# A change to a kernel

A Trainium2 kernel in raw Bass. Each change is traced through the code before it is run; then its result is given, and at the end why.

## The inputs

From the reference program:

~~~python
D_MODEL = 1024
BATCH = 1
SEQ = 256
DEPTH = 1
PLE_DIM = 256
D_FF = 2816
MLA_HEADS = 8
MLA_NOPE = 64
MLA_ROPE = 32
MLA_QK = MLA_NOPE + MLA_ROPE
MLA_V = 64
MLA_Q_RANK = 256
MLA_KV_RANK = 128
ROPE_THETA = 10000.0
DIFF_HEADS = 4
DIFF_QK = 64
DIFF_V = 2 * DIFF_QK
MIX_WIDTH = MLA_HEADS * MLA_V + DIFF_HEADS * DIFF_V
IN_SIZES = (MLA_Q_RANK, MLA_KV_RANK, MLA_ROPE,
            DIFF_HEADS * 2 * DIFF_QK, DIFF_HEADS * 2 * DIFF_QK, DIFF_HEADS * DIFF_V)
N_IN = sum(IN_SIZES)
IN_OFFSETS = [int(v) for v in np.cumsum(IN_SIZES)[:-1]]
Q_BLOCK = 128
EPS = 1e-6
DEPTH_2 = 2
N_EVEN = (DEPTH_2 + 1) // 2
N_ODD = DEPTH_2 // 2
HG_HEADS = 4
HG_DK = 128
HG_DV = 128
HG_WIDTH = HG_HEADS * HG_DK
HG_CHUNK = 32
CV_CH = D_MODEL - HG_HEADS * HG_DV
CV_K = 31
IN_COLS = 4 * HG_WIDTH + 2 * CV_CH
POOL_WINDOWS = (2, 4, 8, 16)
POOL_GROUPS = len(POOL_WINDOWS)
POOL_CH = D_MODEL // POOL_GROUPS
MEM_LEN = 256
XA_HEADS = 4
XA_DH = D_MODEL // XA_HEADS
LN_EPS = 1e-5
RMS_EPS = 1e-6
def setup_inputs(seed=0):
    out = dict(first_inputs(seed))
    for name, value in second_inputs(seed + 1).items():
        if name != "x":
            out[name + "_2"] = value
    return out
def setup_inputs(seed=0):
    import zlib
    import numpy as np
    out = dict(_drawn_inputs(seed))
    spreads = {}
    factors = {'g_ffn1': 5.415,
     'g_mix': 3.133,
     'g_q_lat': 8.0,
     'g_kv_lat': 8.0,
     'g_mla_q': 8.0,
     'g_mla_k': 8.0,
     'g_diff_q': 6.005,
     'g_diff_k': 6.309,
     'g_diff_sub': 5.774,
     'g_ffn2': 7.943,
     'g_ple_in': 8.0,
     'b_ple_gate': 8.0,
     'g_ple_out': 6.263,
     'lb_param_2': 6.795,
     'mem_ln_g_2': 8.0,
     'mem_ln_b_2': 5.492,
     'hg_norm_g_2': 8.0,
     'cv_b_2': 64.0,
     'cv_ln_g_2': 64.0,
     'cv_ln_b_2': 64.0,
     'pool_scale_2': 8.0}
    for name, (base, spread) in spreads.items():
        noise = np.random.default_rng([zlib.crc32(name.encode()), seed]).standard_normal(out[name].shape)
        drawn = base * np.exp(spread * noise) if base else spread * noise
        out[name] = __import__('jax').numpy.asarray(drawn.astype(out[name].dtype))
    for name, factor in factors.items():
        out[name] = (out[name] * factor).astype(out[name].dtype)
    return out
~~~

## The kernel

This version passes the check below. Parts that the changes do not touch are left out, as marked.

~~~python
import math
from contextlib import ExitStack
import numpy as np
import concourse.bass as bass
from concourse import mybir
F32 = mybir.dt.float32
F32R = mybir.dt.float32r
I32 = mybir.dt.int32
ALU = mybir.AluOpType
ACT = mybir.ActivationFunctionType
AX_X = mybir.AxisListType.X
P = 128
S = 256
D = 1024
DC = D // P
# ... lines 16 to 20 left out
HG_HEADS, HG_CHUNK = 4, 32
NCHUNK = S // HG_CHUNK
CV_CH, CV_K = 512, 31
CC = CV_CH // P
POOL_WINDOWS = (2, 4, 8, 16)
BAND = P + max(POOL_WINDOWS)
XA_HEADS = 4
ALPHA = 4 ** 0.25
LN_EPS, RMS_EPS = 1e-5, 1e-6
LAMBDA_INIT = 0.8 - 0.6 * math.exp(0.0)
SCALE_MLA = (NOPE + ROPE) ** -0.5
SCALE_DIFF = DIFF_QK ** -0.5
SCALE_XA = (D // XA_HEADS) ** -0.5
# ... lines 34 to 36 left out
BLK = TILES * P
RAW = 7
RING = 5
FFN_BLOCKS = 3 * FJ
AHEAD = 2
LATER = RAW - 4
WARM = 10
HALF = D // 2
# ... lines 45 to 56 left out
LAT = Q_RANK + KV_RANK + ROPE
# ... lines 58 to 60 left out
QK = NOPE + ROPE
OUT_K = ((0, 1), (2, 4), (5, 6), (7, 3))
AB_OUT = XA_OUT = ((0, 0), (0, 1), (1, 0), (0, 2), (0, 3), (1, 1), (1, 2), (1, 3))
LAYOUT = [("ffn1", FFN_BLOCKS), ("w_in", 12), ("kvup", 1), ("w_dv", 4), ("mem0a", 2), ("qup", 2), ("mem0c", 14),
          ("w_out", 8), ("ffn2", 4), ("ple_proj", 2), ("ffn2b", FFN_BLOCKS - 4), ("mem1a", 2), ("ple_gate", 8), ("ab_in", 20), ("ab_g", 4), ("mem1b", 4), ("ab_out", 8), ("mem1c", 2), ("xa_q0", 8), ("xa_o0", 8),
          ("ffn3", FFN_BLOCKS - AHEAD), ("mem1d", 2), ("pool", 2), ("mem1e", 6),
          ("xa_q1", 8), ("xa_o1", 8), ("ffn4", FFN_BLOCKS - AHEAD)]
FIRST = {}
COUNT = dict(LAYOUT)
NB = 0
# ... lines 71 to 77 stand in the diff
FIRST_CUT = (0, FIRST_W + HALF, FIRST_W + BLK + 2 * S, FIRST_W + BLK + 6 * S)
def first_x(c):
    return 8 + c * S + (0 if c < 2 else BLK)
def loads_of(b):
    return 16 * (b // RAW + (1 if b % RAW else 0))
# ... lines 83 to 127 left out
def pool_bands():
    t, parts = np.arange(P)[:, None], []
# ... lines 130 to 135 left out
def build(nc, x_d, first_d, mem_d, pT, prm_d, id_d, cst_d, late_d, row_d, w_d, out):
    with ExitStack() as ctx:
# ... lines 138 to 141 left out
        PB = [ctx.enter_context(nc.psum_tensor(f"bank{i}", [P, 512], F32)) for i in range(8)]
        w_raw = sb("w_raw", [P, RAW, BLK])
        w_hi = sb("w_hi", [P, RING, BLK], F32R)
        w_lo = sb("w_lo", [P, RING, BLK], F32R)
        xs = sb("xs", [P, DC, 2, S])
        x_hl = sb("x_hl", [P, DC, 2, S], F32R)
        x_hi, x_lo = x_hl[:, :, 0, :], x_hl[:, :, 1, :]
# ... lines 149 to 154 left out
        ident = sb("ident", [P, P])[:]
# ... lines 156 to 158 left out
        ones = sb("ones", [P, P])[:]
        rstd = sb("rstd", [P, S])
        rlat = sb("rlat", [P, 512])
        rv = sb("rv", [P, 512])
# ... lines 163 to 165 left out
        ARENA = 10368
# ... lines 167 to 184 left out
        hg_over, pool_over = scaled[:, 0:4], scaled[:, 4:12]
# ... lines 186 to 192 left out
        def flat(ap):
            return ap.rearrange("p a b -> p (a b)")
# ... lines 195 to 198 left out
        def region(at, *shape):
            n = 1
            for k in shape:
                n *= k
            v = arena[:, at:at + n]
            assert at + n <= ARENA
            if len(shape) == 2:
                v = v.rearrange("p (a b) -> p a b", b=shape[1])
            if len(shape) == 3:
                v = v.rearrange("p (a b c) -> p a b c", b=shape[1], c=shape[2])
            return v, at + n
        q_mla, at = region(0, 8, S)
        k_mla, at = region(at, 8, S)
        v_mla, at = region(at, 2, 512)
        dq, at = region(at, 4, S)
        dk, at = region(at, 4, S)
        dv, at = region(at, 2, 512)
        lat_n, s4 = region(at, 2, LAT)
        sq_b, _ = region(s4, 2, 512)
        lat_sqs, _ = region(s4, 2, LAT)
        sq_q, _ = region(ARENA - 8 * 2 * QK, 2, 2, 4 * QK)
        d_out, _ = region(at, 4, S)
# ... lines 221 to 233 left out
        xa_e, at = region(8 * S, 4, 2, S)
        xa_pt, at = region(at, 2, 2, S)
        ahead_raw, _ = region(at, AHEAD, BLK)
        ahead_hi = [flat(h_hi[:, 4 * k:4 * k + 4, :]) for k in range(AHEAD)]
        ahead_lo = [flat(h_lo[:, 4 * k:4 * k + 4, :]) for k in range(AHEAD)]
        sg, _ = region(0, 2, 512)
        hf, _ = region(2 * 512, 2, 512)
        diag, at = region(4 * 512, 2, P)
        p_raw, at = region(at, 2, S)
        pp, at = region(at, 8, S)
        pp_sq, at = region(at, 8, S)
        gate, at = region(at, 8, S)
        UB = S + CV_K - 1
        NG = HG_HEADS * NCHUNK
        ub, at = region(0, CC, UB)
        conv, at = region(at, CC, S)
        ag, at = region(at, CC, S)
        s0 = at
        logf, at = region(at, HG_HEADS, S)
        eb, _ = region(s0, HG_HEADS, S)
        sc, _ = region(s0, 2, 512)
# ... lines 255 to 261 stand in the diff
        hv, at = region(at, 2, 512)
# ... lines 263 to 271 stand in the diff
        xq = q_mla
        first, _ = region(18 * S, FIRST_CUT[-1])
        first_w = first[:, FIRST_W:FIRST_W + BLK]
        late, _ = region(28 * S, 4 * (BAND + P) + D)
        pool_gain = late[:, 4 * (BAND + P):]
# ... lines 277 to 280 left out
        def sems(names):
            return [sem(n) for n in names.split()]
        x_in = [sem(f"x_in{k}") for k in range(2)]
        first_in = [sem(f"first_in{k}") for k in range(3)]
        mem_in, p_in, prm_in, cst_in, out_done, ones_set = sems("mem_in p_in prm_in cst_in out_done ones_set")
        f_sg, f_h, f_t, f_hh, f_hl = sems("f_sg f_h f_t f_hh f_hl")
        xt_ready, xt_ps, ss_ready, rs_ready, dg_ready, rb_ps, rb_ready = sems(
            "xt_ready xt_ps ss_ready rs_ready dg_ready rb_ps rb_ready")
        raw_in = [sem(f"raw_in{k}") for k in range(RAW)]
        hi_ready, lo_ready, block_done, vec_chain = sems("hi_ready lo_ready block_done vec_chain")
        res_ready, xh_ready, xl_ready, y_ready, na_ready, nd_ready, xn_ready, xd_ready, over_alpha = sems(
            "res_ready xh_ready xl_ready y_ready na_ready nd_ready xn_ready xd_ready over_alpha")
        proj_sq, var_ready, lat_norm, lat_t, lat_hi, lat_lo, v_up, vup_evac, dv_evac = sems(
            "proj_sq var_ready lat_norm lat_t lat_hi lat_lo v_up vup_evac dv_evac")
        dq_sum, dq_n, dq_t, diff_evac, dk_n, dk_t = sems(
            "dq_sum dq_n dq_t diff_evac dk_n dk_t")
        f_gu, k_n, kr_n, k_t, k_evac, q_rot, q_t, q_up = sems("f_gu k_n kr_n k_t k_evac q_rot q_t q_up")
        mem_stat, mem_xn, mem_t, mem_g, mem_hi, mem_lo, mem_evac = sems("mem_stat mem_xn mem_t mem_g mem_hi mem_lo mem_evac")
        lam_prod, lam_ps, le_ready, bias_in, lb_ready = sems("lam_prod lam_ps le_ready bias_in lb_ready")
        s_ps, s_biased, s_max, s_exp, s_prob, t_ps, t_copy, o_ps = sems("s_ps s_biased s_max s_exp s_prob t_ps t_copy o_ps")
        mla_hi, mla_lo, do_sq, do_stat, do_rows, do_bc, do_n, do_hi, do_lo = sems(
            "mla_hi mla_lo do_sq do_stat do_rows do_bc do_n do_hi do_lo")
        pin_hi, pin_lo, pp_evac, pp_sqr, pp_sum, pp_stat, pp_var, gate_z, gate_sig = sems(
            "pin_hi pin_lo pp_evac pp_sqr pp_sum pp_stat pp_var gate_z gate_sig")
# ... lines 305 to 312 stand in the diff
        xq_evac, xo_hi, xo_lo, late_in, pool_w, pool_ps, pool_hi, pool_lo, zt_ps = sems(
            "xq_evac xo_hi xo_lo late_in pool_w pool_ps pool_hi pool_lo zt_ps")
        ahead_in, ahead_h, ahead_l = sems("ahead_in ahead_h ahead_l")
        row_in, y_set = sems("row_in y_set")
        LN = {v: k for k, v in enumerate((5, 6, 7, 8, 9, 10))}
        ROOTS = (("rms", 0), "mem", ("rms", 1), "lat", ("rms", 2), ("rms", 3), "ho", "conv",
                 *((v, t) for v in LN for t in range(2)))
        ROOT = {name: k + 1 for k, name in enumerate(ROOTS)}
        FFN3, FFN4 = FIRST["ffn3"] - AHEAD, FIRST["ffn4"] - AHEAD
# ... lines 322 to 357 left out
        def half(bank, k):
            return PB[bank][:, (k % 2) * S:(k % 2) * S + S]
# ... lines 360 to 393 left out
        def _(sp):
            for k in range(4):
                if k < 3:
                    cut = slice(*FIRST_CUT[k:k + 2])
                    sp.dma_start(first[:, cut], first_d[:, cut]).then_inc(first_in[k], 16)
# ... lines 399 to 404 stand in the diff
                if b == 7:
                    sp.dma_start(ident, id_d).then_inc(prm_in, 16)
                    sp.dma_start(prm[:], prm_d).then_inc(prm_in, 16)
                if b == 8:
                    sp.dma_start(mem_tok, mem_d).then_inc(mem_in, 16)
                if b == 12:
                    sp.dma_start(cst[:], cst_d).then_inc(cst_in, 16)
                if b - LATER in AHEAD_AT:
                    l, free = AHEAD_AT[b - LATER]
                    sp.wait_ge(block_done, free)
                    for k in range(AHEAD):
                        sp.dma_start(ahead_raw[:, k, :], w_d[NB + AHEAD * l + k]).then_inc(ahead_in, 16)
                if b - LATER in (FIRST["ffn3"] + 6, FIRST["ffn4"] + 6):
                    l = 0 if b < FIRST["ffn4"] else 1
                    sp.wait_ge(t_ps, NH + XA_HEADS * (l + 1))
                    sp.dma_start(ln_rows, row_d[l]).then_inc(row_in, 16)
                if b - LATER == FIRST["ffn3"] + 8:
                    sp.wait_ge(block_done, FIRST["xa_q0"])
                    sp.dma_start(late, late_d).then_inc(late_in, 16)
                if b - RAW in WHOLE:
                    sp.wait_ge(block_done, b - RAW + 1)
                elif b > RAW:
                    sp.wait_ge(lo_ready, split_of(b - RAW))
                sp.dma_start(w_raw[:, b % RAW, :], w_d[b]).then_inc(raw_in[b % RAW], 16)
            for t in range(2):
                for h in range(2):
                    if t and h:
                        sp.wait_ge(xd_ready, 4)
                    else:
                        sp.wait_ge(xn_ready, XN[10] + DC * t + 4 * h + 4)
                    c, s = slice(4 * h, 4 * h + 4), slice(t * P, (t + 1) * P)
                    sp.dma_start(out[:, c, s], xs[:, c, 0, s]).then_inc(out_done, 16)
            sp.wait_ge(out_done, 16 * 4)
        @block.gpsimd
        def _(pool):
            nc.gpsimd.memset(ones, 1.0).then_inc(ones_set, 1)
            nc.gpsimd.memset(minus_half, -0.5).then_inc(ones_set, 1)
            pool.wait_ge(ones_set, 2)
            def root(name, y, v):
                pool.wait_ge(var_ready, ROOT[name])
                nc.gpsimd.tensor_tensor(y, v, minus_half[:, 0:y.shape[1]], ALU.pow).then_inc(rooted, 1)
# ... lines 446 to 484 left out
        def _(act):
# ... lines 486 to 496 left out
            def blk():
                behind(nb[0])
                nb[0] += 1
                return nb[0] - 1
            def done(b):
                act.wait_ge(block_done, b + 1)
            def x_hi_of(v, lo=0, hi=DC):
                for c in range(lo, hi):
# ... lines 505 to 511 left out
                    nc.scalar.activation(x_hi[:, c, :], turned_x(v, c), ACT.Copy, scale=col(GAIN[v], c)).then_inc(xh_ready, 1)
            def x_square(v, h):
                for t in range(2):
                    if v:
                        act.wait_ge(xt_ready, XT[v] + 2 * h + t + 1)
                    k = 2 * h + t
                    nc.scalar.activation(x_part(h, t, 1), x_part(h, t), ACT.Square, accum_out=sq_sum[v][:, k:k + 1]).then_inc(ss_ready, 1)
            def embedding(k):
                done(FIRST["ple_proj"] + k // 2)
                w = slice(2 * k, 2 * k + 2)
                nc.scalar.activation(flat(pp[:, w, :]), PB[PP_BANK[k]][:, :], ACT.Copy).then_inc(pp_evac, 1)
                nc.scalar.activation(flat(pp_sq[:, w, :]), PB[PP_BANK[k]][:, :], ACT.Square).then_inc(pp_sqr, 1)
# ... lines 524 to 535 left out
            def memory_hi():
                for k in range(4):
                    w = slice(2 * k, 2 * k + 2)
                    act.wait_ge(mem_g, 2 * k + 2)
                    nc.scalar.activation(m_hi[:, w, :], mem_f[:, w, :], ACT.Copy).then_inc(mem_hi, 1)
# ... lines 541 to 546 left out
            def token_ffn(f, b0):
                b1 = b0 + (2 if f == 1 else 0)
                def sig(n):
                    w = FFN_W[n]
                    if n == 5:
                        act.wait_ge(f_gu, f + 1)
                    else:
                        done((b1 if n else b0) + ffn_place("G", n, 3))
                    if n:
                        act.wait_ge(f_h, 12 * f + 2 * n)
                    elif f < 2:
                        act.wait_ge(rooted, ROOT["rms", 2 * f])
                    for t in range(2):
                        if n == 5 and t:
                            done(b1 + ffn_place("G", n, 3))
                        scale = rs_tok[2 * f][:, t:t + 1] if f < 2 else 1.0
                        nc.scalar.activation(sg[:, t, 0:w], PB[t][:, 0:w], ACT.Silu, scale=scale).then_inc(f_sg, 1)
                def hidden_hi(n):
                    for k in range(FFN_LO[n]):
                        act.wait_ge(f_t, FFN_LO_ALL * f + 2 * n + k + 1)
# ... lines 567 to 579 stand in the diff
                    behind(FIRST["ple_proj"])
                    embedding(0)
                    embedding(1)
                    behind(FIRST["ple_proj"] + 1)
                for i in range(4):
# ... lines 585 to 625 left out
            def ln_x(v, t, lo=0, hi=DC):
                s = slice(t * P, (t + 1) * P)
                for c in range(lo, hi):
# ... lines 629 to 631 left out
                    for k, (a, b) in enumerate(XH_PART):
                        if v in (6, 9) and c == b - 1:
                            act.wait_ge(xn_ready, XN[v] + DC * t + b)
                            nc.scalar.activation(x_hi[:, a:b, s], xs[:, a:b, 0, s], ACT.Copy).then_inc(xh_ready, 1)
# ... lines 636 to 646 left out
            def mem_blocks(l, lo, hi):
                for m in range(lo, hi):
                    b = nb[0]
                    kind, k, i = fill(l, m)
                    if kind == "k":
                        done(b)
                        nc.scalar.activation(k_mem[l][:, k, :], k_bank(l, k)[:, 0:S], ACT.Copy).then_inc(mem_evac, 1)
                    elif i == 3:
                        done(b)
                        for t in range(2):
                            nc.scalar.activation(v_mem[l][:, t, k * HALF:(k + 1) * HALF], v_bank(l, k)[t][:, :], ACT.Copy, scale=1.0 / ALPHA
                                                 ).then_inc(mem_evac, 1)
                    blk()
            def exponentials(n, head):
# ... lines 661 to 666 left out
                else:
                    scale = SCALE_MLA if head[0] == "mla" else SCALE_XA
# ... lines 669 to 748 left out
            for k, (a, n) in enumerate(LAT_PARTS):
                for t in range(2):
                    nc.scalar.activation(lat_sqs[:, t, a:a + n], PB[4 + t][:, a:a + n], ACT.Square,
                                         accum_out=lat_ss[:, 2 * k + t:2 * k + t + 1]).then_inc(proj_sq, 1)
# ... lines 753 to 757 left out
            for k, (a, n) in enumerate(LAT_PARTS):
                for t in range(2):
                    nc.scalar.activation(lat_n[:, t, a:a + n], PB[4 + t][:, a:a + n], ACT.Copy,
                                         scale=lat_r[:, 2 * k + t:2 * k + t + 1]).then_inc(lat_norm, 1)
# ... lines 762 to 836 left out
            for c in range(2):
                nc.scalar.activation(h_hi[:, 6 + c, :], p_raw[:, c, :], ACT.Copy).then_inc(pin_hi, 1)
# ... lines 839 to 848 left out
            act.wait_ge(block_done, FREE[4])
            for c in range(DC):
                act.wait_ge(res_ready, c + 1)
                nc.scalar.activation(x_hi[:, c, :], xs[:, c, 0, :], ACT.Copy).then_inc(xh_ready, 1)
            ends = flat(bsum).rearrange("p (g s) -> p g s", s=HG_CHUNK)[:, :, HG_CHUNK - 1:HG_CHUNK]
            for n in range(20):
                b = FIRST["ab_in"] + n
                if n < 8 and n % 2:
                    done(b)
                    nc.scalar.activation(ag[:, n // 2, :], half(4 + n % 4, 0), ACT.Sigmoid).then_inc(ag_sig, 1)
                if n == 12:
                    act.wait_ge(f_ready, HG_HEADS)
                    nc.scalar.activation(logf[:, :, :], logf[:, :, :], ACT.Ln).then_inc(logf_ready, 1)
                blk()
                if 8 <= n < 12:
# ... lines 864 to 866 left out
                    nc.scalar.activation(hk[:, h, :], half(4 + n % 4, 0), ACT.Sigmoid, scale=-1.0).then_inc(f_sig, 1)
# ... lines 868 to 871 left out
                    nc.scalar.activation(hk[:, h, :], hk[:, h, :], ACT.Copy, scale=upper[:, h:h + 1]).then_inc(k_ready, 1)
                if 12 <= n < 16:
                    done(b)
                    nc.scalar.activation(hq[:, n - 12, :], half(4 + n % 4, 0), ACT.Copy).then_inc(q_evac, 1)
                if n in (17, 19):
                    c = (n - 16) // 2
                    done(b)
                    nc.scalar.activation(hv[:, :, c * S:(c + 1) * S],
                                         PB[4 + 2 * c][:, :].rearrange("p (t n) -> p t n", n=S), ACT.Copy).then_inc(v_copy, 1)
                if n == 14:
                    act.wait_ge(b_ready, 1)
                    nc.scalar.activation(eb[:, :, :], bsum[:, :, :], ACT.Exp).then_inc(e_ready, 1)
                    nc.scalar.activation(kt[:, :, :], bsum[:, :, :], ACT.Exp, scale=-1.0).then_inc(e_ready, 1)
                    nc.scalar.activation(decay.rearrange("p (g o) -> p g o", o=1), ends, ACT.Exp
                                         ).then_inc(e_ready, 1)
            act.wait_ge(sc_ps, 1)
# ... lines 888 to 913 stand in the diff
            mem_blocks(1, 4, 5)
            def conv_norm(c):
                act.wait_ge(conv_t, c // 2 + 1)
                nc.scalar.activation(conv[:, c, :], half(4 + c // 2, c), ACT.Silu, scale=col("cv_g", c),
# ... lines 918 to 925 stand in the diff
            for c in range(CC):
                act.wait_ge(conv_ln, c + 1)
                nc.scalar.activation(x_hi[:, 4 + c, :], conv[:, c, :], ACT.Copy, scale=1.0 / ALPHA).then_inc(cy_hi, 1)
            for n in range(6):
# ... lines 930 to 943 left out
            for c in range(DC):
# ... lines 945 to 947 left out
                nc.scalar.activation(x_hi[:, c, :], pooled(c), ACT.Copy, scale=pool_over[:, c:c + 1]).then_inc(pool_hi, 1)
# ... lines 949 to 967 left out
        def _(dve):
# ... lines 969 to 974 left out
            def mark(ins):
                ins.then_inc(vec_chain, 1)
                chain[0] += 1
            def settle():
                dve.wait_ge(vec_chain, chain[0])
# ... lines 980 to 986 left out
            def blk():
                behind(nb[0])
                nb[0] += 1
                return nb[0] - 1
            def done(b):
                dve.wait_ge(block_done, b + 1)
            def low(dst, src, hi, signal):
                nc.vector.tensor_tensor(dst, src, hi.bitcast(F32), ALU.subtract).then_inc(signal, 1)
            def low_gain(dst, src, g, hi, signal):
                nc.vector.scalar_tensor_tensor(dst, src, g, hi.bitcast(F32), ALU.mult, ALU.subtract).then_inc(signal, 1)
# ... lines 997 to 1081 left out
            def lower_bounds():
# ... lines 1083 to 1087 left out
                nc.vector.tensor_scalar(upper, lower, -1.0, 1.0, ALU.mult, ALU.add).then_inc(lb_ready, 1)
# ... lines 1089 to 1100 left out
            def parameters():
                dve.wait_ge(prm_in, 32)
# ... lines 1103 to 1114 left out
            def token_ffn(f, b0):
# ... lines 1116 to 1131 left out
                        times(hf[:, t, 0:S], PB[t][:, S:2 * S], t, sg[:, t, 0:S]).then_inc(f_h, 1)
                def hidden_lo(n):
                    for k in range(FFN_LO[n]):
                        dve.wait_ge(f_hh, FFN_LO_ALL * f + 2 * n + k + 1)
                        j = 2 * k + (4 if n == 5 else 0)
# ... lines 1137 to 1143 stand in the diff
                if f == 0:
                    parameters()
                if f == 1:
                    behind(FIRST["ple_proj"])
                    behind(FIRST["ple_proj"] + 1)
# ... lines 1149 to 1178 left out
                    hidden(n)
                    behind(b1 + ffn_place("U", n, 3))
                behind(b1 + 56)
                hidden_lo(4)
                behind(b1 + 57)
# ... lines 1184 to 1191 stand in the diff
                    x_update(v, 0)
                    behind(b1 + 62)
                    behind(b1 + 63)
                    x_lo_of(v, 0, 4)
                    behind(b1 + 64)
# ... lines 1197 to 1208 left out
            def residual_rows(f):
                dve.wait_ge(row_in, 16 * (f - 1))
                dve.wait_ge(xt_ps, 12 + 4 * LN[V_IN[f]] + 4)
                parts = [(x_part(h, t, 1), [quarters(ln_rows[:, k, h * HALF:(h + 1) * HALF]) for k in range(2)])
# ... lines 1213 to 1216 left out
                for x, (_, b) in parts:
                    nc.vector.tensor_tensor(x, x, b, ALU.add).then_inc(xt_ready, 1)
# ... lines 1219 to 1231 left out
            def ln_stats(v, t):
# ... lines 1233 to 1235 left out
                nc.vector.tensor_scalar(ln_var[:, t:t + 1], ln_mv[t][:, 1:2], eps, None, ALU.add).then_inc(var_ready, 1)
            def ln_norm(v, t):
                dve.wait_ge(rooted, ROOT[v, t])
# ... lines 1239 to 1253 left out
            def mem_blocks(lo, hi):
                for m in range(lo, hi):
                    blk()
            def softmax_in(n, head):
# ... lines 1258 to 1270 left out
                else:
                    scale = SCALE_MLA if head[0] == "mla" else SCALE_XA
# ... lines 1273 to 1303 left out
            def memory_attention(l):
                n0 = NH + XA_HEADS * l
                steps = {2: "a b a", 3: "b m0", 4: "p0 b m1", 5: "p1 b", 6: "b m2 p2", 7: "b l0 l1 m3 p3 b l2 b b l3 b b"}
                ahead = 0
# ... lines 1308 to 1502 left out
            def embed(c):
                dve.wait_ge(gate_sig, c + 1)
                link(nc.vector.tensor_tensor(gate[:, c, :], gate[:, c, :], pp[:, c, :], ALU.mult))
                nc.vector.tensor_tensor(xs[:, c, 0, :], turned_x(3, c), gate[:, c, :], ALU.add).then_inc(res_ready, 1)
            for c in range(DC):
# ... lines 1508 to 1510 left out
                nc.vector.tensor_tensor(gate[:, c, :], half(GATE_BANK[c], 0), rstd[:], ALU.mult).then_inc(gate_z, 1)
# ... lines 1512 to 1522 left out
            def conv_taps(n):
                for _ in range(min(n, CC * CV_K - sum(taps))):
                    c = [c for c in range(CC) if taps[c] < CV_K and sum(taps) >= comes[c]]
                    c = min(c, key=lambda i: (i == last[0], taps[i]))
                    k, last[0] = taps[c], c
                    src, w = ub[:, c, k:k + S], col("cv_w", c * CV_K + k)
                    if k == 0:
                        dve.wait_ge(u_ready, c + 1)
                        ins = nc.vector.tensor_scalar(conv[:, c, :], src, w, col("cv_b", c), ALU.mult, ALU.add)
                    else:
                        dve.wait_ge(vec_chain, made[c])
                        ins = nc.vector.scalar_tensor_tensor(conv[:, c, :], src, w, conv[:, c, :], ALU.mult, ALU.add)
                    if k < CV_K - 1:
                        mark(ins)
                        made[c] = chain[0]
                    else:
                        ins.then_inc(conv_done, 1)
                    taps[c] += 1
            def masked_scores():
                dve.wait_ge(sc_ps, 1)
                dve.wait_ge(hk_ready, 4)
                for t in range(2):
# ... lines 1545 to 1552 stand in the diff
                    nc.vector.tensor_tensor(ub[:, n // 2, CV_K - 1:], half(3 + n % 4, 0), ag[:, n // 2, :], ALU.mult
                                            ).then_inc(u_ready, 1)
                conv_taps(ahead[n])
                if n == 12:
                    dve.wait_ge(logf_ready, 1)
                    nc.vector.tensor_tensor_scan(flat(bsum), flat(go_on), flat(logf), 0.0, ALU.mult, ALU.add).then_inc(b_ready, 1)
                if n == 15:
                    dve.wait_ge(e_ready, 2)
                    dve.wait_ge(k_ready, HG_HEADS)
                    nc.vector.tensor_tensor(kt[:, :, :], kt[:, :, :], hk[:, :, :], ALU.mult).then_inc(hk_ready, 1)
                if n == 16:
                    dve.wait_ge(q_evac, HG_HEADS)
                    nc.vector.tensor_tensor(hq[:, :, :], hq[:, :, :], eb[:, :, :], ALU.mult).then_inc(hk_ready, 1)
                if n == 17:
                    dve.wait_ge(hk_ready, 1)
                    dve.wait_ge(e_ready, 3)
                    nc.vector.tensor_tensor(flat(hk).rearrange("p (g s) -> p g s", s=HG_CHUNK),
                                            flat(kt).rearrange("p (g s) -> p g s", s=HG_CHUNK),
                                            decay.rearrange("p (g o) -> p g o", o=1).broadcast_to([P, NG, HG_CHUNK]), ALU.mult
                                            ).then_inc(hk_ready, 1)
                if n == 0:
                    blk()
                if n != 1:
# ... lines 1576 to 1582 stand in the diff
                dve.wait_ge(e_ready, 3)
                dve.wait_ge(ds_ps, (NCHUNK - 1) * (h + 1))
                mark(nc.vector.tensor_copy(state_of(h, 1), PB[0][:, 0:P]))
                for n in range(1, NCHUNK - 1):
                    settle()
                    ins = nc.vector.scalar_tensor_tensor(state_of(h, n + 1), state_of(h, n),
                                                         decay[:, h * NCHUNK + n:h * NCHUNK + n + 1],
                                                         PB[n % 4][:, n // 4 * P:n // 4 * P + P], ALU.mult, ALU.add)
                    if n < NCHUNK - 2:
                        mark(ins)
# ... lines 1593 to 1604 stand in the diff
            settle()
            for t in range(2):
# ... lines 1607 to 1633 stand in the diff
                low_gain(x_lo[:, 4 + c, :], conv[:, c, :], 1.0 / ALPHA, x_hi[:, 4 + c, :], cy_lo)
            for n in range(5):
                blk()
            ln_first(5)
            ln_stats(5, 0)
# ... lines 1639 to 1670 left out
            for c in range(4, DC):
                nc.vector.tensor_scalar(xs[:, c, 0, P:S], turned_n(10, c, 1), col("ln_g", LN_COL[10] + c),
                                        col("ln_b", LN_COL[10] + c), ALU.mult, ALU.add).then_inc(xd_ready, 1)
        @block.tensor
        def _(pe):
            nb = [0]
            def blk():
                nb[0] += 1
                return nb[0] - 1
# ... lines 1680 to 1695 left out
            def whole_chunk(b, out, x, ready):
                pe.wait_ge(raw_in[b % RAW], loads_of(b))
                for k in range(TILES):
                    ready(k)
                    ins = nc.tensor.matmul(out, w_raw[:, b % RAW, k * P:(k + 1) * P], x[:, k, 0, :], start=k == 0, stop=k == TILES - 1)
                ins.then_inc(block_done, 1)
# ... lines 1702 to 1797 left out
            def token_rows(b, outs, chunks, w, hi, lo, start, stop=False, ready=None):
                arrived(b)
                for k, c in enumerate(chunks):
                    if ready:
                        ready(c)
                    for t in range(2):
                        s, o = slice(t * P, (t + 1) * P), slice(k * w, (k + 1) * w)
                        ins = three(outs[t][:, 0:w], hi[:, c, s], lo[:, c, s], w_hi[:, slot(b), o], w_lo[:, slot(b), o],
                                    start=start and k == 0, stop=stop and k == len(chunks) - 1)
                ins.then_inc(block_done, 1)
# ... lines 1808 to 1945 left out
            def mem_blocks(l, lo, hi):
                for m in range(lo, hi):
                    b = blk()
                    kind, n, i = fill(l, m)
                    if kind == "k":
                        if l == 0 or n >= 2:
                            pe.wait_ge(mem_evac, k_evacs(l, n))
                        if l == 0 and n == 7:
                            pe.wait_ge(s_max, 10)
                        chunk(b, k_bank(l, n)[:, 0:S], m_hi, m_lo)
                        continue
                    if i == 0 and (l or n):
                        pe.wait_ge(mem_evac, 20 if l else 2)
                        if l and n:
                            pe.wait_ge(na_ready, 2 * LN[8] + 2)
                            pe.wait_ge(nd_ready, 2 * LN[8] + 2)
                    arrived(b)
                    for k in range(2):
                        for t in range(2):
                            c, q, w = 2 * i + k, slice(t * P, (t + 1) * P), slice(k * HALF, (k + 1) * HALF)
                            ins = three(v_bank(l, n)[t][:, :], m_hi[:, c, q], m_lo[:, c, q], w_hi[:, slot(b), w], w_lo[:, slot(b), w],
                                        start=i == 0 and k == 0, stop=i == 3 and k == 1)
                    ins.then_inc(block_done, 1)
# ... lines 1969 to 2209 left out
            for c in range(DC):
# ... lines 2211 to 2217 left out
                if c == 1:
# ... lines 2219 to 2221 left out
                    nc.tensor.matmul(half(5, 1), ones, flat(diag), start=True, stop=True).then_inc(rb_ps, 1)
                elif c > 1:
                    chunk(b, half(GATE_BANK[c], 0), x_hi, x_lo)
            for n in range(20):
# ... lines 2226 to 2240 left out
                elif b in WHOLE:
                    whole_chunk(b, half(4 + n % 4, 0), xs, lambda k: pe.wait_ge(res_ready, k + 1))
# ... lines 2243 to 2245 left out
            for t in range(2):
                s = slice(t * P, (t + 1) * P)
                for h in range(HG_HEADS):
                    ins = nc.tensor.matmul(PB[t][:, h * P:(h + 1) * P], kt[:, h, s], hq[:, h, s], start=True, stop=True)
            ins.then_inc(sc_ps, 1)
            pe.wait_ge(hk_ready, 4)
            for t in range(2):
# ... lines 2253 to 2262 stand in the diff
                pe.wait_ge(kend_tr, 2)
                pe.wait_ge(sc_ready, 2)
                if h:
                    pe.wait_ge(st_ready, h)
                for n in range(NCHUNK - 1):
                    r, t = slice(n % 4 * HG_CHUNK, (n % 4 + 1) * HG_CHUNK), n // 4
                    nc.tensor.matmul(PB[n % 4][:, t * P:(t + 1) * P], kend_t[r, t, h * P:(h + 1) * P],
                                     hv[r, t, h * P:(h + 1) * P], start=True, stop=True).then_inc(ds_ps, 1)
# ... lines 2271 to 2311 stand in the diff
            for c in range(CC):
                for t in range(2):
                    ins = nc.tensor.transpose(half(4 + c // 2, c)[:, t * P:(t + 1) * P], xs[:, c, 1, t * P:(t + 1) * P], ident)
                if c % 2:
                    ins.then_inc(conv_t, 1)
            token_out(5, AB_OUT, "ab_out", lambda c: pe.wait_ge(hy_lo, c + 1) if c < 4 else pe.wait_ge(cy_lo, c - 3), lambda i: None)
# ... lines 2318 to 2326 left out
            for h in range(2):
                for k in range(2):
                    for c in (4 * h + k, 4 * h + k + 2):
                        nc.tensor.matmul(pooled(c)[:, 0:BAND], xs[:, c, 1, 0:P], band(c // 2, 0), start=True, stop=False,
                                         skip_group_check=True)
                        ins = nc.tensor.matmul(pooled(c)[:, P:S], xs[:, c, 1, P:S], band(c // 2, 1), start=False, stop=True,
                                               skip_group_check=True)
# ... lines 2334 to 2340 left out
            for t in range(2):
# ... lines 2342 to 2344 left out
                for g in range(4):
# ... lines 2346 to 2350 left out
                    if t and g % 2:
                        ins.then_inc(block_done, 1)
# ... lines 2353 to 2367 left out
def columns(w):
    k, n = w.shape[0] // P, w.shape[1] // P
    return w.reshape(k, P, n, P).transpose(2, 1, 0, 3).reshape(n, P, k * P)
# ... lines 2371 to 2373 left out
def token_blocks(w, width, per):
    k, n = w.shape[0] // (per * P), w.shape[1] // width
    return w.reshape(k, per, P, n, width).transpose(3, 0, 2, 1, 4).reshape(n, k, P, per * width)
# ... lines 2377 to 2395 left out
def weight_stream(x):
    parts = {}
# ... lines 2398 to 2401 left out
        parts[name] = token_ffn_blocks(g, u, d)
    parts["ffn2"], parts["ffn2b"] = parts["ffn2"][:4], parts["ffn2"][4:]
    w = x["w_in"][0]
    at = np.cumsum([0, Q_RANK, KV_RANK, ROPE, 512, 512, 512])
# ... lines 2406 to 2418 left out
    parts["mem0a"], parts["mem0c"] = mem[0][:2], mem[0][2:]
    at = 0
    for name in ("mem1a", "mem1b", "mem1c", "mem1d", "mem1e"):
        parts[name] = mem[1][at:at + COUNT[name]]
        at += COUNT[name]
    parts["w_out"] = out_blocks(x["w_out"][0], [(h, pair) for h in range(2) for pair in OUT_K])
    parts["ple_gate"] = columns(x["w_ple_gate"][0])
    parts["ple_proj"] = x["w_ple_proj"][0].reshape(2, P, 2, 4, P).transpose(2, 1, 3, 0, 4).reshape(2, P, BLK)
# ... lines 2427 to 2433 stand in the diff
        parts[f"xa_o{l}"] = out_blocks(x["xa_wo_2"][l], [(h, (2 * j, 2 * j + 1)) for h, j in XA_OUT])
    parts["pool"] = x["pool_w_2"][0].reshape(2, 2, 2, P, S).transpose(0, 3, 1, 2, 4).reshape(2, P, BLK)
    ahead = [parts[name][:AHEAD] for name in ("ffn3", "ffn4")]
    parts["ffn3"], parts["ffn4"] = parts["ffn3"][AHEAD:], parts["ffn4"][AHEAD:]
    return np.concatenate([parts[name] for name, count in LAYOUT] + ahead)
# ... lines 2439 to 2452 left out
        at = PRM["rope_" + name[-1]]
# ... lines 2454 to 2484 left out
~~~

## The check

Each version is built for the chip and then run in the instruction-level simulator with its race detector on. The run must end, and the outputs must be finite and agree with the reference within bounds. A version can fail by a data race, a semaphore race, a deadlock, NaN or inf, wrong values, a read of memory that it has not written, or a refusal by the build. The simulator fills memory that was never written with NaN and refuses most reads of bytes that still belong to an earlier tile. The race detector takes semaphore waits and drains, with what follows from them, as order. Queue order serves between TensorE's matmuls and transposes, except in the row-tile case below; on another engine it does not order a compute instruction's write after an earlier compute instruction's read, whatever the distance. It also counts as data races, when nothing orders them, two engines on one PSUM bank and 32-partition quadrant, reads included; two matmuls from different row tiles of one tiling mode into one bank and quadrant; and two Pool instructions in which different Q7 cores both read or both write the same 16 partitions, the cores being counted from each operand's start partition. A wait on an engine's compute instruction covers its earlier compute instructions. Most reads of SBUF or PSUM bytes last written under another tensor's name are refused, padding included.

## Change 1, to the kernel above

~~~diff
--- before.py
+++ after.py
@@ -71,7 +71,7 @@
 for _name, _count in LAYOUT:
     FIRST[_name] = NB
     NB += _count
-WHOLE = [FIRST["ab_in"] + n for n in (0, 1, *range(20, 24))]
+WHOLE = [FIRST["ab_in"] + n for n in (0, 1, *range(12, 16), *range(20, 24))]
 def parts_of(b):
     return b + 1 - sum(w <= b for w in WHOLE)
 FIRST_W = 8 + 2 * S
@@ -255,7 +255,7 @@
         s1 = at
         bsum, at = region(at, HG_HEADS, S)
         go_on = kv_mem[:, 3, 0:4 * S].rearrange("p (a b) -> p a b", b=S)
-        ho_sq_buf, _ = region(s1, HG_HEADS, S)
+        ho_sq_buf, _ = region(s1, 2, HALF)
         s2 = at
         hk, at = region(at, HG_HEADS, S)
         hq, at = region(at, HG_HEADS, S)
@@ -263,9 +263,9 @@
         s3 = at
         kt, at = region(at, HG_HEADS, S)
         kend_t, _ = region(s3, 2, 512)
-        hg, at = region(at, HG_HEADS, S)
-        ho_rc, ho_dg = rstd[:, 0:2 * HG_HEADS], region(s3, 2 * HG_HEADS, P)[0]
-        ho = ag
+        hg, at = region(at, 2, HALF)
+        ho_rc, ho_ss = rstd[:, 0:2 * HG_HEADS], rstd[:, 2 * HG_HEADS:4 * HG_HEADS]
+        ho = flat(ag).rearrange("p (t n) -> p t n", n=HALF)
         state = [xs[:, 4 * k:4 * k + 4, 1, :].rearrange("p c (n v) -> p c n v", v=P) for k in range(2)]
         def state_of(h, n):
             return state[h % 2][:, n // 2, n % 2, :]
@@ -305,8 +305,8 @@
         ag_sig, u_ready, f_sig, f_ready, k_ready, logf_ready, b_ready, q_evac, v_copy = sems(
             "ag_sig u_ready f_sig f_ready k_ready logf_ready b_ready q_evac v_copy")
         e_ready, hk_ready = sems("e_ready hk_ready")
-        sc_ps, sc_ready, kend_ps, kend_tr, ds_ps, st_ready, ho_ps, ho_sq, ho_sum, rooted, ho_da, ho_dd, ho_bc = sems(
-            "sc_ps sc_ready kend_ps kend_tr ds_ps st_ready ho_ps ho_sq ho_sum rooted ho_da ho_dd ho_bc")
+        sc_ps, sc_ready, kend_ps, kend_tr, ds_ps, st_ready, ho_ps, ho_sq, rooted, hy_t = sems(
+            "sc_ps sc_ready kend_ps kend_tr ds_ps st_ready ho_ps ho_sq rooted hy_t")
         g_silu, hy_f, hy_hi, hy_lo = sems("g_silu hy_f hy_hi hy_lo")
         conv_done, conv_ps, conv_stat, conv_na, conv_nd, conv_t, conv_ln, cy_hi, cy_lo = sems(
             "conv_done conv_ps conv_stat conv_na conv_nd conv_t conv_ln cy_hi cy_lo")
@@ -399,6 +399,8 @@
                 if k:
                     sp.dma_start(w_raw[:, k, :], w_d[k]).then_inc(raw_in[k], 16)
             for b in range(4, NB):
+                if b == 5:
+                    sp.wait_ge(first_in[2], 16)
                 if b in (5, 6):
                     h = b - 5
                     sp.dma_start(xs[:, 4 * h:4 * h + 4, 0, :], x_d[:, 4 * h:4 * h + 4, :]).then_inc(x_in[h], 16)
@@ -567,13 +569,15 @@
                         j = 2 * k + (4 if n == 5 else 0)
                         nc.scalar.activation(flat(h_hi[:, j:j + 2, :]), PB[2 + k][:, :], ACT.Copy).then_inc(f_hh, 1)
                 for i in range(AHEAD if f >= 2 else 0, 4):
+                    if f == 0 and i < 2:
+                        act.wait_ge(x_in[i], 16)
+                        x_square(0, i)
+                    if f == 0 and i == 3:
+                        act.wait_ge(prm_in, 32)
+                        sig(0)
                     behind(b0 + ffn_place("G", 0, i))
-                    if f == 0 and i in (1, 2):
-                        act.wait_ge(x_in[i - 1], 16)
-                        x_square(0, i - 1)
-                if f == 0:
-                    act.wait_ge(prm_in, 32)
-                sig(0)
+                if f:
+                    sig(0)
                 if f >= 2:
                     residual_in(f)
                 if f == 1:
@@ -888,26 +892,22 @@
             for t in range(2):
                 act.wait_ge(kend_ps, t + 1)
                 nc.scalar.activation(kend_t[:, t, :], PB[2 + t][:, :], ACT.Copy).then_inc(kend_tr, 1)
-            def gate_silu(h):
-                done(FIRST["ab_g"] + h)
-                nc.scalar.activation(hg[:, h, :], half(6 + h % 2, h // 2), ACT.Silu).then_inc(g_silu, 1)
-            gate_silu(0)
             for h in range(HG_HEADS):
-                if h < HG_HEADS - 1:
-                    gate_silu(h + 1)
-                else:
+                if h == HG_HEADS - 2:
+                    done(FIRST["ab_g"] + 3)
+                    for t in range(2):
+                        nc.scalar.activation(hg[:, t, :], PB[6 + t][:, :], ACT.Silu).then_inc(g_silu, 1)
+                if h == HG_HEADS - 1:
                     blk()
                     blk()
                     mem_blocks(1, 2, 3)
                 act.wait_ge(ho_ps, h + 1)
-                nc.scalar.activation(ho[:, h, :], half(4 + h % 2, 0), ACT.Copy)
-                nc.scalar.activation(ho_sq_buf[:, h, :], half(4 + h % 2, 0), ACT.Square).then_inc(ho_sq, 1)
+                for t in range(2):
+                    w, k = slice(h * P, (h + 1) * P), 2 * h + t
+                    nc.scalar.activation(ho_sq_buf[:, t, w], PB[4 + t][:, w], ACT.Square, accum_out=ho_ss[:, k:k + 1]).then_inc(ho_sq, 1)
                 if 0 < h < HG_HEADS - 1:
                     blk()
             mem_blocks(1, 3, 4)
-            act.wait_ge(rooted, ROOT["ho"])
-            for i in range(HG_HEADS):
-                nc.scalar.activation(ho_dg[:, i, :], ident, ACT.Copy, scale=ho_rc[:, i:i + 1]).then_inc(ho_da, 1)
             act.wait_ge(conv_stat, 1)
             nc.scalar.activation(x_part(0, 0, 1), quarters(PB[2][:, :]), ACT.Identity, scale=ln_r[:, 0:1], bias=ln_m[:, 0:1]
                                  ).then_inc(conv_na, 1)
@@ -918,8 +918,11 @@
                                      bias=col("cv_lnb", c)).then_inc(conv_ln, 1)
             act.wait_ge(block_done, FREE["hy"])
             for h in range(HG_HEADS):
-                act.wait_ge(hy_f, h + 1)
-                nc.scalar.activation(x_hi[:, h, :], ho[:, h, :], ACT.Copy).then_inc(hy_hi, 1)
+                if h < 2:
+                    act.wait_ge(hy_t, h + 1)
+                else:
+                    act.wait_ge(hy_lo, h - 1)
+                nc.scalar.activation(x_hi[:, h, :], half(1 - h % 2, h // 2), ACT.Copy, scale=hg_over[:, h:h + 1]).then_inc(hy_hi, 1)
             mem_blocks(1, 5, 6)
             for c in range(CC):
                 conv_norm(c)
@@ -1137,7 +1140,7 @@
                         low(flat(h_lo[:, j:j + 2, :]), PB[2 + k][:, :], flat(h_hi[:, j:j + 2, :]), f_hl)
                 for i in range(AHEAD if f >= 2 else 0, 4):
                     behind(b0 + ffn_place("G", 0, i))
-                    if f == 0 and i == 2:
+                    if f == 0 and i == 0:
                         token_rstd(0)
                 if f >= 2:
                     residual_rows(f)
@@ -1184,8 +1187,8 @@
                 behind(b1 + 58)
                 last_hidden()
                 behind(b1 + 59)
+                hidden_lo(5)
                 behind(b1 + 60)
-                hidden_lo(5)
                 behind(b1 + 61)
                 if f < 2:
                     v = 2 * f + 1
@@ -1545,8 +1548,8 @@
                     nc.vector.copy_predicated(sc[:, t, :].rearrange("p (h q) -> p h q", q=P), bc(causal.bitcast(I32), HG_HEADS),
                                               PB[t][:, :].rearrange("p (h q) -> p h q", q=P)).then_inc(sc_ready, 1)
             dve.wait_ge(ones_set, 5)
-            ahead = (0, 0, 0, 2, 3, 2, 3, 2, 3, 0, 0, 0, 3, 0, 0, 0, 0, 0, 6, 5)
-            behind_lo = (0, 5, 2, 0, 3, 0, 3, 0, 0, 6, 4, 5, 0, 4, 4, 0, 0, 7, 0, 0)
+            ahead = (0, 0, 5, 1, 4, 1, 4, 0, 0, 0, 0, 23, 12, 0, 0, 11, 0, 0, 0, 20)
+            behind_lo = (0, 0, 2, 0, 3, 0, 3, 0, 0, 0, 0, 0, 0, 0, 0, 0, 0, 0, 0, 0)
             for n in range(20):
                 if n < 8 and n % 2:
                     dve.wait_ge(ag_sig, n // 2 + 1)
@@ -1576,7 +1579,7 @@
                     blk()
                 conv_taps(behind_lo[n])
             masked_scores()
-            conv_taps(9)
+            conv_taps(10)
             for h in range(HG_HEADS):
                 if h >= 2:
                     dve.wait_ge(ho_ps, h - 1)
@@ -1593,12 +1596,18 @@
                 ins.then_inc(st_ready, 1)
                 if h >= 2:
                     blk()
-                conv_taps((8, 8, 5, 14)[h])
-            dve.wait_ge(ho_sum, 1)
-            nc.vector.tensor_scalar(rv[:, 0:2 * HG_HEADS], PB[0][:, 0:2 * HG_HEADS], 1.0 / P, RMS_EPS, ALU.mult, ALU.add
-                                    ).then_inc(var_ready, 1)
+                conv_taps((6, 7, 3, 2)[h])
+            dve.wait_ge(ho_sq, 2 * HG_HEADS)
+            nc.vector.tensor_scalar(rv[:, 0:2 * HG_HEADS], ho_ss, 1.0 / P, RMS_EPS, ALU.mult, ALU.add).then_inc(var_ready, 1)
             conv_taps(CC * CV_K)
             blk()
+            dve.wait_ge(rooted, ROOT["ho"])
+            dve.wait_ge(g_silu, 2)
+            for h in (0, 2, 1, 3):
+                for t in range(2):
+                    w, k = slice(h * P, (h + 1) * P), 2 * h + t
+                    nc.vector.scalar_tensor_tensor(ho[:, t, w], PB[4 + t][:, w], ho_rc[:, k:k + 1], hg[:, t, w], ALU.mult, ALU.mult
+                                                   ).then_inc(hy_f, 1)
             dve.wait_ge(conv_ps, 1)
             for t in range(2):
                 mark(nc.vector.bn_stats(ln_bn[t][:, 0:6], PB[2 + t][:, :]))
@@ -1607,27 +1616,15 @@
                 mark(nc.vector.bn_aggr(ln_mv[t], ln_bn[t][:, 0:6]))
             settle()
             nc.vector.tensor_scalar(ln_var.rearrange("p (t o) -> p t o", o=1), ln_var_of, LN_EPS, None, ALU.add).then_inc(var_ready, 1)
-            dve.wait_ge(rooted, ROOT["ho"])
-            for i in range(HG_HEADS, 2 * HG_HEADS):
-                nc.vector.tensor_scalar(ho_dg[:, i, :], ident, ho_rc[:, i:i + 1], None, ALU.mult).then_inc(ho_dd, 1)
+            blk()
             dve.wait_ge(rooted, ROOT["conv"])
             nc.vector.tensor_scalar(ln_m[:, 0:1], ln_mv[0][:, 0:1], ln_r[:, 0:1], -1.0, ALU.mult, ALU.mult).then_inc(conv_stat, 1)
             nc.vector.tensor_scalar(x_part(0, 1, 1), quarters(PB[3][:, :]), ln_mv[1][:, 0:1], ln_r[:, 1:2], ALU.subtract, ALU.mult
                                     ).then_inc(conv_nd, 1)
-            dve.wait_ge(g_silu, HG_HEADS)
-            for h in range(HG_HEADS):
-                dve.wait_ge(ho_sq, h + 1)
-                mark(nc.vector.tensor_tensor(ho[:, h, :], ho[:, h, :], hg[:, h, :], ALU.mult))
-            blk()
-            mem_blocks(2, 3)
-            settle()
-            for h in range(HG_HEADS):
-                dve.wait_ge(ho_bc, h // 2 + 1)
-                nc.vector.scalar_tensor_tensor(ho[:, h, :], ho[:, h, :], hg_over[:, h:h + 1], half(1 - h // 2, h),
-                                               ALU.mult, ALU.mult).then_inc(hy_f, 1)
             for h in range(HG_HEADS):
                 dve.wait_ge(hy_hi, h + 1)
-                low(x_lo[:, h, :], ho[:, h, :], x_hi[:, h, :], hy_lo)
+                low_gain(x_lo[:, h, :], half(1 - h % 2, h // 2), hg_over[:, h:h + 1], x_hi[:, h, :], hy_lo)
+            mem_blocks(2, 3)
             mem_blocks(3, 6)
             for c in range(CC):
                 dve.wait_ge(cy_hi, c + 1)
@@ -2253,10 +2250,18 @@
                 for h in range(HG_HEADS):
                     ins = nc.tensor.transpose(PB[2 + t][:, h * P:(h + 1) * P], hk[:, h, t * P:(t + 1) * P], ident)
                 ins.then_inc(kend_ps, 1)
-            def output_gate(h):
-                if h >= 2:
-                    pe.wait_ge(g_silu, h - 1)
-                whole_chunk(blk(), half(6 + h % 2, h // 2), xs, lambda k: None)
+            def output_gate(i):
+                b = blk()
+                if b not in WHOLE:
+                    token_rows(b, PB[6:8], (2 * i, 2 * i + 1), HALF, x_hi, x_lo, i == 0, i == 3)
+                    return
+                pe.wait_ge(raw_in[b % RAW], loads_of(b))
+                for k in range(2):
+                    for t in range(2):
+                        ins = nc.tensor.matmul(PB[6 + t][:, :], xs[:, 2 * i + k, 0, t * P:(t + 1) * P],
+                                               w_raw[:, b % RAW, k * HALF:(k + 1) * HALF], start=i == 0 and k == 0, stop=i == 3 and k == 1,
+                                               skip_group_check=True)
+                ins.then_inc(block_done, 1)
             pe.wait_ge(v_copy, 2)
             output_gate(0)
             for h in range(HG_HEADS):
@@ -2271,41 +2276,32 @@
                 if h < HG_HEADS - 1:
                     output_gate(h + 1)
                 else:
-                    pe.wait_ge(g_silu, h)
+                    pe.wait_ge(g_silu, 1)
                     mem_blocks(1, 2, 3)
                 pe.wait_ge(st_ready, h + 1)
-                if h >= 2:
-                    pe.wait_ge(ho_sq, h - 1)
-                o = PB[4 + h % 2]
+                if h:
+                    pe.wait_ge(ho_sq, 2 * h)
+                w = slice(h * P, (h + 1) * P)
                 for t in range(2):
-                    nc.tensor.matmul(o[:, t * P:(t + 1) * P], hv[:, t, h * P:(h + 1) * P], sc[:, t, h * P:(h + 1) * P],
-                                     start=t == 0, stop=False, skip_group_check=True)
+                    nc.tensor.matmul(PB[4 + t][:, w], sc[:, t, w], hv[:, t, w], start=True, stop=False, skip_group_check=True)
                 for n in range(1, NCHUNK):
-                    s = slice(n * HG_CHUNK, (n + 1) * HG_CHUNK)
-                    ins = nc.tensor.matmul(o[:, s], state_of(h, n), hq[:, h, s], start=False, stop=True, skip_group_check=True)
+                    r, s = slice(n % 4 * HG_CHUNK, (n % 4 + 1) * HG_CHUNK), slice(n * HG_CHUNK, (n + 1) * HG_CHUNK)
+                    ins = nc.tensor.matmul(PB[4 + n // 4][r, w], hq[:, h, s], state_of(h, n), start=False, stop=True,
+                                           skip_group_check=True)
                 ins.then_inc(ho_ps, 1)
-            pe.wait_ge(g_silu, HG_HEADS)
-            mem_blocks(1, 3, 4)
-            for h in range(HG_HEADS):
-                pe.wait_ge(ho_sq, h + 1)
-                for t in range(2):
-                    ins = nc.tensor.matmul(PB[0][:, 2 * h + t:2 * h + t + 1], ho_sq_buf[:, h, t * P:(t + 1) * P], ones[:, 0:1],
-                                           start=True, stop=True)
-            ins.then_inc(ho_sum, 1)
-            mem_blocks(1, 4, 5)
+            pe.wait_ge(g_silu, 2)
+            mem_blocks(1, 3, 5)
             for c in range(CC):
                 pe.wait_ge(conv_done, c + 1)
                 for t in range(2):
                     ins = nc.tensor.transpose(PB[2 + t][:, c * P:(c + 1) * P], conv[:, c, t * P:(t + 1) * P], ident)
             ins.then_inc(conv_ps, 1)
-            pe.wait_ge(ho_da, HG_HEADS)
-            for i in range(2 * HG_HEADS):
-                if i == HG_HEADS:
-                    pe.wait_ge(ho_dd, HG_HEADS)
-                h = i // 2
-                ins = nc.tensor.matmul(half(1 - h // 2, h)[:, i % 2 * P:i % 2 * P + P], ones, ho_dg[:, i, :], start=True, stop=True)
-                if i % 4 == 3:
-                    ins.then_inc(ho_bc, 1)
+            for k, h in enumerate((0, 2, 1, 3)):
+                pe.wait_ge(hy_f, 2 * k + 2)
+                for t in range(2):
+                    ins = nc.tensor.transpose(half(1 - h % 2, h // 2)[:, t * P:(t + 1) * P], ho[:, t, h * P:(h + 1) * P], ident)
+                if k % 2:
+                    ins.then_inc(hy_t, 1)
             mem_blocks(1, 5, 6)
             pe.wait_ge(conv_na, 1)
             pe.wait_ge(conv_nd, 1)
@@ -2427,7 +2423,7 @@
     q, f, v, g, a, ag = np.split(x["ab_w_in_2"][0], 6, axis=1)
     gated = np.stack([columns(a), columns(ag)], 1).reshape(2 * CC, P, BLK)
     parts["ab_in"] = np.concatenate([gated, columns(np.concatenate([f, q], 1)), row_values(v)])
-    parts["ab_g"] = columns(g)
+    parts["ab_g"] = token_blocks(g, HALF, 2)[0]
     parts["ab_out"] = out_blocks(x["ab_w_out_2"][0], [(h, (2 * j, 2 * j + 1)) for h, j in AB_OUT])
     for l in range(2):
         parts[f"xa_q{l}"] = columns(x["xa_wq_2"][l])
~~~

### Trace

1. Hunks in order.
- `WHOLE` gains `ab_in` blocks 12..15 (q columns).
- `ho_sq_buf`, `hg`, `ho` become token-major `[2, 512]`. `ho_ss` is new at `rstd[:, 8:16]`; `ho_dg` goes.
- Semaphores: `ho_sum`, `ho_da`, `ho_dd`, `ho_bc` go; `hy_t` comes.
- SP waits `first_in[2]` at b=5.
- ACT's squares and `sig(0)` move earlier for f=0.
- ACT's head loop: gate silu once per bank (6, 7), squares with `accum_out`; `x_hi` comes from PSUM banks 0/1.
- DVE: `token_rstd(0)` and `hidden_lo(5)` move earlier, tap counts change, `hy_f` is computed from banks 4/5, `low_gain` reads banks 0/1, one `blk` moves.
- PE: gate and head outputs are token-major; `hy` transposes replace the broadcasts.
- Host: `ab_g` repacked.

2. `WHOLE`. Blocks 12..15 take `whole_chunk(b, half(4 + n % 4, 0), xs, ...)`, waiting `res_ready`. `parts_of` counts by `w <= b`, and SP's refill tests `b - RAW in WHOLE`, waiting `block_done`. `split_of` and `behind` are left out, but the same list already carries 0, 1 and 20..23. The q evacuation banks stay put.

3. Space. `ub` 1144, `conv` 2168, `ag` 3192, `logf` 4216, `bsum` 5240, `hk` 6264, `hq` 7288, `hv` 8312, `kt` 9336, `hg` 10360, against 10368. It fits. `ho_sq_buf` at 4216 lies over `bsum`. ACT's first square follows `ho_ps` 1, which follows PE's `sc` matmuls using `hq` from DVE, which needs `e_ready`; DVE's `hk_ready` 3 waits `e_ready` 3, so the Exp reads of `bsum` have completed.

4. f=0 start. ACT now does `x_in[0]`, squares, `behind(G0)`, `x_in[1]`, squares, `behind(G1)`. DVE blocks in `token_rstd(0)` after its own `behind(G0)`. Can this be a cycle? SP issues blocks 4..7 without a split wait (`elif b > RAW`), and `first_in[2]` needs only a DMA, so both `x_in` arrive. ACT's second square needs only block G0, which DVE has passed too. `sig(0)` then needs `prm_in` 32, loaded at b=7, and `done` of G3 before `behind` of G3; `mem_blocks` uses that same order, done then blk. No cycle shows.

5. `hidden_lo(5)` before `behind(b1 + 60)`. It waits `f_hh`, from ACT after PE's transposes. Width 256 gives j=4, so it writes `h_lo` chunks 4..5, not the 0..3 of n=4. The delayed split belongs to a block after 60. The PE transpose position is left out; nothing printed makes a loop.

6. Taps. Total is 4*31=124. Old sums before the products at n=3, 5, 7: 5+2=7, then 7+2+3+3=15, then 15+2+3+3=23. New: 5+2=7, 7+1+4+3=15, 15+1+4+3=23. The same thresholds are met. The tap order depends only on cumulative state, so channel finishing order for `conv_done` is unchanged. After the loop: 89, then 10, then 6+7+3+2 gives 117; `conv_taps(CC * CV_K)` finishes 7.

7. Gate. `token_blocks(g, HALF, 2)[0]` has k=4, n=1, giving `[4, 128, 1024]`; block i holds chunks 2i, 2i+1 side by side, matching `xs[:, 2 * i + k, 0, ...]` against `w_raw[..., k * HALF:]`. All four are in `WHOLE`, so the `token_rows` branch is not taken. Banks 6 and 7 each start once at i=0,k=0 and stop at i=3,k=1. ACT reads after `done(ab_g + 3)`, issued by PE at h=2 before it needs `st_ready` 3; ACT has by then served heads 0 and 1. PE's `g_silu` 1 frees bank 6, 2 frees bank 7, in place of 3 and 4.

8. Heads. Scores `[key, query]` as lhsT against `hv` give tokens by dv in `PB[4 + t][:, w]`; the states add with lhsT `hq[:, h, s]` on partitions r. n=1 goes to bank 4 rows 32..63, n=4 to bank 5 rows 0..31, n=7 to rows 96..127. All have K=128, so one row tile. The Trainium skill says `first_mm` clears bits, not data, in the bank; head 1's start clears head 0's bits, but head 0 is finished. `pe.wait_ge(ho_sq, 2 * h)` keeps ACT's reads of the bank apart: 2, 4, 6.

9. Norm. `ho_ss` column 2h+t receives each `accum_out`; DVE waits 8 and divides by 128. `ho_rc` is indexed alike. Earlier `rstd` reads by DVE for `gate_z` precede by many waits. Whether an unseen name shares columns 8..15 is left out. `hy_f` takes PSUM as the only PSUM input, with SBUF scalar and `hg`: legal. It writes `ho` over `ag`, whose DVE reads are covered by the `u_ready` waits in the taps.

10. `hy` transposes. k=0,1 are heads 0, 2 in bank 1; k=2,3 are heads 1, 3 in bank 0. Waits `hy_f` 2, 4, 6, 8 match DVE's head order. ACT: head 0 on bank 1 after `hy_t` 1; head 1 on bank 0 after `hy_t` 2; head 2 on bank 1 after `hy_lo` 1; head 3 on bank 0 after `hy_lo` 2. DVE reads head h after `hy_hi` h+1. While DVE reads bank 1 for head 0, ACT can only be on bank 0; the alternation holds to head 3. The skill's PSUM page makes reads by two engines on one bank and quadrant a collision; these waits separate them.

11. `mem_blocks(1, 3, 5)`. Could block 4 write bank 4 or 5 under `hy_f`? `k_bank` is left out. The old g_silu 3 then 4 waits before blocks 2 and 3 suggest banks 6 and 7 in turn, with `mem_evac` for reuse. The conv transposes into 4/5 follow `conv_nd`, after all `hy_f` reads.

12. `token_out(5, ...)`. Its first block waits `hy_lo` 1 and 2. Formerly all reads of banks 0/1 ended before the first `hy_lo`; now heads 1..3 are still read there. If its output banks include 0 or 1, its waits for later `hy_lo` counts or the arrival of an `ab_out` split could order it; DVE's `mem_blocks(2, 3)` now stands after the last `low_gain`, which may provide the latter. Banks and split distance are left out, so this stays an unproven risk.

13. Waits: ACT's `conv_stat` needs `conv_ps`, needing block 4, whose DVE blk calls before that point are unchanged in number (two, then one). ACT reaches `hy_t` without needing block 5. No cycle.

14. Forecast: the printed lines close. The riskiest new access is ACT's read of head 2 in bank 1 beside DVE's head 0 read, closed by `act.wait_ge(hy_lo, h - 1)`. The residual doubt is a bank race with `token_out`, which rests on unseen lines. A pass is expected.

Verdict before the run: it passes the check (chance of passing: 66 in 100).

### Result

The version passed the check. It also gave the right result on a Trainium2 chip.

## Why change 1 passed

A near version failed with a data race:

~~~text
PsumBankConflict: PSUM bank conflict (core 0): PE WRITE(bank4) and the earlier Activation READ(bank4) both use PSUM bank 4, partitions 0-31, and nothing orders them: the earlier instruction is Activation instruction #494 and engine PE is only synchronized with Activation instructions through #493.
Prior Instruction I-2083 : ACT Activation wait:S[ho_ps]>=1 out=[dt.float32@arena_set+4216:[[10368, 128], [1, 128]], dt.float32@rstd_set+8:[[256, 128], [1, 1]]] in=[dt.float32@bank4_set:[[512, 128], [1, 128]], 0, 1, 0] func=ActivationFunctionType.Square  update:S[ho_sq]++1
[cut]
~~~

From that version to this one (the hunks that bear on the fault; 4 others are left out):

~~~diff
--- before.py
+++ after.py
@@ -2277,4 +2280,6 @@
                     mem_blocks(1, 2, 3)
                 pe.wait_ge(st_ready, h + 1)
+                if h:
+                    pe.wait_ge(ho_sq, 2 * h)
                 w = slice(h * P, (h + 1) * P)
                 for t in range(2):
~~~

The change puts all four heads into the same two PSUM banks, 4 and 5, one 128-column slice per head. Before it, heads alternated banks with `PB[4 + h % 2]`. So PE's matmuls for head h+1 write the banks that ACT may still be squaring for head h, at other columns.

The line that keeps this right is `if h:` with `pe.wait_ge(ho_sq, 2 * h)`. Each head adds two `ho_sq` increments, so PE waits for 2, 4 and 6.

The near version lacks that wait. Its message names an ACT Square of bank 4 after `ho_ps` 1, writing `rstd_set+8`. That is head 0, t=0, the first `ho_ss` column. PE was synchronized with ACT only through #493, and the read is #494. The PE instruction is cut; it is likely head 1's first matmul into bank 4. The deciding rule, from the message and the skill's PSUM page, is that two engines on one bank and quadrant collide even at disjoint columns.

ACT and DVE must also stay apart in banks 0 and 1. ACT waits `hy_lo` 1 before head 2 returns to bank 1 and `hy_lo` 2 before head 3 returns to bank 0. DVE takes head h only after `hy_hi` h+1.

The trace in hindsight. The forecast was right. Step 8 decided it: it names `pe.wait_ge(ho_sq, 2 * h)` and its values 2, 4, 6, the wait whose absence the near version's message shows. Step 14 ranks the `hy_lo` wait as the riskiest place instead; step 10 closes that one correctly. The recounts hold: `hg` ends at 10360 of 10368, and the taps run 89, 99, 117, with 7 left.



Steps 2, 5, 9, 11 and 12 rest partly on left-out lines: split counts, FFN block places, other users of `rstd`, `k_bank`, and the banks of `token_out`. The simulator pass settles the open doubt of step 12 for the checker: no conflict between `token_out` and the reads of banks 0 and 1 was found. The correct chip run is separate evidence that the result is right there.

To carry over. When a change moves outputs that alternated between PSUM banks into column slices of shared banks, check that the writer of the next slice waits for the other engine's reads of the previous slice, because disjoint columns do not separate engines within a bank and quadrant.
